# A transformer layer: sparse attention, gated linear recurrence, and feed-forward

A Trainium2 kernel in Tile, and a series of changes to it. Each change is traced through the code, then its result is given.

The kernel splits operands into high and low float32r parts, a ring of SBUF slots feeds the weights' parts to PE, and each product of two split operands is a sum of three matmuls in PSUM. PE keeps its program order through `tc.manual_schedule`, while Tile schedules the other engines and makes all semaphores. Attention runs over four head pairs and eight blocks of 128 queries: `scores` computes near keys and far keys of the query's residue modulo 4, `turn` transposes the probabilities, and `values` accumulates four blocks in one PSUM bank. The `Fill` object places projection matmuls between these steps. The PSUM tags "mm", "t", "s" and "o" have two banks each, and a tile waits until an earlier tile of its tag has been read out.

## The inputs

The reference program's inputs, by name, type and shape:

~~~text
x: float32 [1, 1024, 1024]
norm1_g: float32 [1, 1024]
w_in: float32 [1, 1024, 3584]
attn_norm_g: float32 [1, 512]
hgrn_norm_g: float32 [1, 512]
hgrn_lb_logits: float32 [2, 512]
w_out: float32 [1, 1024, 1024]
norm2_g: float32 [1, 1024]
w_up: float32 [1, 1024, 5632]
conv_w: float32 [1, 3, 2816]
conv_b: float32 [1, 2816]
w_down: float32 [1, 2816, 1024]
final_norm_g: float32 [1024]
~~~

## The kernel

This version passes the check below. Parts that the changes do not touch are left out, as marked.

~~~python
import math
from contextlib import ExitStack
from itertools import islice
import concourse.bass as bass
import concourse.tile as tile
from concourse import mybir
from concourse._compat import with_exitstack
from concourse.masks import make_identity
F32 = mybir.dt.float32
F32R = mybir.dt.float32r
I32 = mybir.dt.int32
AF = mybir.ActivationFunctionType
ALU = mybir.AluOpType
PSUM = bass.MemoryType.PSUM
P = 128
SEQ = 1024
DM = 1024
NCT = DM // P
H2 = 512
NH = 8
DH = 64
NG = 4
NFF = 22
EPS = 1e-6
KS = 4
NPAIR = 10
BIG = 1e30
V_G1 = 0
V_AG = 8
V_HG = 12
V_LB = 16
V_G2 = 24
V_CW = 32
V_CB = V_CW + 3 * NFF
V_GF = V_CB + NFF
V_N = V_GF + 8
def f32(ap):
    return ap.bitcast(F32)
class Ring:
    def __init__(self, nc, pool, plan, tag="w", raws=5, depth=5, low=None):
        self.nc, self.pool, self.tag = nc, pool, tag
        self.RAWS, self.DEPTH, self.low = raws, depth, low or nc.gpsimd
        self.plan, self.at, self.live, self.n = list(plan), 0, {}, 0
        self.raws = 0
        self.aside = {}
        self.on_vector = ()
        self.order = self.pin = lambda ins: ins
        self.high = nc.scalar.copy
    def raw(self, src=None):
        t = self.pool.tile([P, H2], F32, tag=f"raw{self.tag}", name=f"raw{self.tag}{self.raws}", bufs=self.RAWS)
        self.raws += 1
        if src is not None:
            t = t[:, : src.shape[-1]]
            self.order(self.nc.sync.dma_start(t, src))
        return t
    def fill(self, count=99):
        while count and self.at < len(self.plan):
# ... lines 58 to 68 left out
            else:
                self.n += 1
                hi = self.pool.tile([P, H2], F32R, tag=f"{self.tag}hi", name=f"{self.tag}hi{i}", bufs=self.DEPTH)
                lo = self.pool.tile([P, H2], F32R, tag=f"{self.tag}lo", name=f"{self.tag}lo{i}", bufs=self.DEPTH)
# ... lines 73 to 76 left out
    def get(self, key):
        return self.live[key]
    def done(self, key):
        del self.live[key]
        self.n -= key not in self.aside
        self.fill()
class Mix:
    def __init__(self, nc, w):
        self.nc, self.w, self.g1 = nc, w, None
    def part(self, i):
        return self.w[:, H2 * i : H2 * (i + 1)]
    def a11(self, ring):
        self.g0, self.v0, self.v1 = (ring.raw(self.part(i)) for i in range(3))
        return self.g0
    def s1(self, ring):
        self.s = ring.raw()
        self.nc.vector.tensor_add(self.s, self.v0, self.v1)
        self.nc.vector.tensor_sub(self.v0, self.g0, self.v0)
        return self.s
    def s2(self, ring):
        self.nc.vector.tensor_sub(self.s, self.s, self.g0)
        return self.s
    def s3(self, ring):
        return self.v0
    def a12(self, ring):
        if self.g1 is None:
            self.g1 = ring.raw(self.part(3))
        return self.g1
    def s4(self, ring):
        self.nc.vector.tensor_sub(self.s, self.a12(ring), self.s)
        return self.s
    def a22(self, ring):
        return self.v1
class DownMix:
    def __init__(self, nc, pool, w, k, s, t, r, order):
        self.nc, self.pool, self.w, self.k, self.order = nc, pool, w, k, order
        self.s, self.t, self.r = s, t, r
    def load(self, f, i, t):
        self.order(self.nc.sync.dma_start(t, self.w[2 * self.k + f, :, i * H2 : (i + 1) * H2]))
        return t
    def a22(self, ring):
        self.s = self.load(1, 1, self.s)
        return self.s
    def s1(self, ring):
        self.load(0, 1, self.t)
        self.nc.vector.tensor_add(self.s, self.t, self.s)
        return self.s
    def a11(self, ring):
        self.load(0, 0, self.r)
        return self.r
    def s3(self, ring):
        self.nc.vector.tensor_sub(self.t, self.r, self.t)
        return self.t
    def s2(self, ring):
        self.nc.vector.tensor_sub(self.s, self.s, self.r)
        return self.s
    def a12(self, ring):
        self.load(1, 0, self.r)
        return self.r
    def s4(self, ring):
        self.nc.vector.tensor_sub(self.s, self.r, self.s)
        return self.s
class Fill:
    def __init__(self):
        self.q, self.credit = [], 0.0
    def add(self, *gens):
        self.q += gens
    def run(self, us=1e9):
        self.credit += us
        while self.q and self.credit > 0:
            c = next(self.q[0], None)
            if c is None:
                self.q.pop(0)
            else:
                self.credit -= c
        if us > 1e6:
            self.credit = 0.0
@with_exitstack
def hybrid_kernel(ctx: ExitStack, tc: tile.TileContext, xT, w_qk, w_tok, w_hg, w_out, w_up,
                  w_down, vecs, amask, hmask, out):
    nc = tc.nc
    PE, DVE, ACT, POOL = nc.tensor, nc.vector, nc.scalar, nc.gpsimd
    ctx.enter_context(tc.manual_schedule(engines={mybir.EngineType.PE}))
    def pool(name, side, **kw):
        return tc.tile_pool(name=name, bufs=1, side=side, reuse_waits="tile", **kw)
    cpool = ctx.enter_context(pool("const", "left"))
    ringp = ctx.enter_context(pool("ring", "left"))
    vec = cpool.tile([P, V_N], F32, name="vec")
    nc.scalar.dma_start(vec, vecs)
    ACT.preload_act_table_set("natural_log_exp_and_others")
    ones_r = cpool.tile([P, P], F32R, name="ones")
    ones = f32(ones_r)
    lb = cpool.tile([P, 96], F32, name="lb")
    epool = ctx.enter_context(pool("eps", "right"))
    eps_ = epool.tile([P, 120], F32, name="eps")
# ... lines 172 to 174 left out
    ident = rv.tile([P, P], F32, name="ident")
    R1T = rv.tile([P, P], F32, name="R1T")
# ... lines 177 to 182 left out
    def want(key, src):
        plan.append(((key, 0), src[:, 0:H2]))
        plan.append(((key, 1), src[:, H2 : 2 * H2]))
    def want_tok(key, g):
        for i in range(4):
            plan.append(((key, i), w_tok[g, i // 2, :, (i % 2) * H2 : (i % 2 + 1) * H2]))
    def want_iv(i):
        def piece(c):
            def load(ring):
                t = ring.raw()
                w = w_tok[2:4, c // 4, :, (c % 4) * 256 : (c % 4 + 1) * 256]
                ring.order(nc.sync.dma_start(t.rearrange("p (g n) -> p g n", g=2), w.rearrange("g p n -> p g n")))
                return t
            return load
        for c in range(NCT):
            plan.append(((("iv", i), c), piece(c)))
    def want_hg(kind, h):
        want((kind, h), w_hg[4 * {"hq": 0, "hf": 1, "hg": 2}[kind] + h])
# ... lines 201 to 216 left out
    HG = [(x, h, hf, hf == 1) for h in range(2) for x in ("hf", "hq", "hg") for hf in range(2)]
# ... lines 218 to 225 left out
    def out_order(hf, d):
        order = [(p, e) for p in range(2) for e in (d, d + 1)]
        return sorted(order, key=lambda x: x[1]) if (hf, d) == (0, 0) else order
    for hf in range(2):
        for d in range(0, NCT, 2):
            for part, e in out_order(hf, d):
                plan.append(((("out", hf, e), part), w_out[e, :, part * H2 : (part + 1) * H2]))
    def part(f, i):
        return w_up[f, :, H2 * i : H2 * (i + 1)]
    for f in range(NFF):
# ... lines 236 to 243 left out
    def col(j):
        return vec[:, j : j + 1]
    def rstd(y, t, ss, inv):
        ACT.activation(t, ss, AF.Ln, bias=epst, scale=inv)
        ACT.activation(y, t, AF.Exp, scale=-0.5)
        ACT.activation(t, y, AF.Square)
        DVE.scalar_tensor_tensor(t, ss, EPS / inv, t, op0=ALU.add, op1=ALU.mult)
        ACT.activation(t, t, AF.Identity, bias=onehalf, scale=-0.5 * inv)
        DVE.tensor_mul(y, t, y)
        return y
    def rstd_part(y, t, ss, inv):
        ACT.activation(t, ss, AF.Ln, bias=epst, scale=inv)
        ACT.activation(y, t, AF.Exp, scale=-0.5)
        ACT.activation(t, y, AF.Square)
        DVE.scalar_tensor_tensor(t, ss, EPS / inv, t, op0=ALU.add, op1=ALU.mult)
        DVE.scalar_tensor_tensor(y, t, -3.0 / inv, y, op0=ALU.add, op1=ALU.mult)
        return y
    def parts_of(x, tile):
        hi, lo = tile("hi"), tile("lo")
        ACT.copy(hi, x)
        DVE.tensor_sub(lo, x, f32(hi))
        return hi, lo
    def sum_parts(ps, parts):
        for i, x in enumerate(parts):
            PE.matmul(ps, ones_r, x, start=(i == 0), stop=(i == len(parts) - 1))
    def rtile(name, dt=F32):
        return rv.tile([P, H2], dt, tag="r", name=name, bufs=8)
    def vtile(shape, dt, name):
        return rv.tile(shape, dt, tag="v", name=name, bufs=2)
    u_cm = pool("u", "left")
    up_ = u_cm.__enter__()
    uhi = up_.tile([P, NCT, SEQ], F32R, name="uhi")
    ulo = up_.tile([P, NCT, SEQ], F32R, name="ulo")
    R1 = up_.tile([P, SEQ], F32, name="R1")
    ps1_cm = pool("ps1", "left", space=PSUM)
    ps1 = ps1_cm.__enter__()
    def bank(tag, name):
        return ps1.tile([P, H2], F32, tag=tag, name=name, bufs=2)
    at_cm = pool("at", "right")
    at = at_cm.__enter__()
    drv_cm = tc.tile_pool(name="drv", bufs=1, space=bass.MemoryType.DRAM)
    drv = drv_cm.__enter__()
    def aside(i):
        t = at.tile([P, 2, H2], F32R, tag="k0", name=f"tw{i}", bufs=2)
        return t[:, 0], t[:, 1]
    ring.aside = {(("qk", 1), i): aside for i in range(2)}
    ring.aside["a12", 1] = None
    warm = bank("mm", "warm")
    def busy(n):
        for _ in range(n):
            PE.matmul(warm[:, :P], ones, ones, start=True, stop=True)
    busy(8)
    between = {(("qk", 0), 0, 0): (4, 1), (("qk", 0), 0, 1): (2, 0)}
    pin = tc.keep_in_program_order
    xts = {hf: vtile([P, NCT, H2], F32, f"xt{hf}") for hf in range(2)}
    def load_x(hf, c):
        pin(nc.sync.dma_start(xts[hf][:, c], xT[c, :, halves[hf]]))
    sums = {}
    def scale_x(hf, c):
        t = halves[hf]
        x = xts[hf][:, c]
        pin(ACT.mul(uhi[:, c, t], x, col(V_G1 + c)))
        pin(DVE.scalar_tensor_tensor(ulo[:, c, t], x, col(V_G1 + c), f32(uhi[:, c, t]), op0=ALU.mult, op1=ALU.subtract))
    squares = {}
    def square_x(hf, c, order=lambda ins: ins):
        sq = squares[hf, c] = rtile(f"sq{hf}_{c}")
        order(ACT.activation(sq, xts[hf][:, c], AF.Square))
    def sum_x(hf, c, order=lambda ins: ins):
        if c == 1:
            sums[hf] = squares[hf, 0]
        order(DVE.tensor_add(sums[hf], sums[hf], squares[hf, c]))
    def rms1(hf):
        ss = bank("t", f"ss{hf}")
        PE.matmul(ss, ones, sums[hf], start=True, stop=True)
        st = bank("t", f"sst{hf}")
        for i in range(4):
            PE.matmul(st[:, i : i + 1], sums[hf][:, i * P : (i + 1) * P], ones[:, 0:1], start=True, stop=True)
        rstd(R1[:, halves[hf]], rtile(f"rt{hf}"), ss, 1.0 / DM)
        tm = rv.tile([P, 64], F32, name=f"rst{hf}")
        rstd(R1T[:, 4 * hf : 4 * hf + 4], tm[:, 0:4], st[:, 0:4], 1.0 / DM)
    ring.order = ring.pin = pin
    load_x(0, 0)
# ... lines 326 to 349 left out
    def dense(key, hf, evac, last, tag="mm"):
        t = halves[hf]
        ps = bank(tag, f"p{key}{hf}".translate({ord(x): "_" for x in "(', )"}))
        for c in range(NCT):
            hi, lo = ring.get((key, c // 4))
            s = slice((c % 4) * P, (c % 4 + 1) * P)
            b = between.get((key, hf, c), (0, 0))
            PE.matmul(ps, hi[:, s], uhi[:, c, t], start=(c == 0), stop=False)
            busy(b[0])
            PE.matmul(ps, hi[:, s], ulo[:, c, t], start=False, stop=False)
            PE.matmul(ps, lo[:, s], uhi[:, c, t], start=False, stop=(c == NCT - 1))
            busy(b[1])
            if last and c % 4 == 3:
                ring.done((key, c // 4))
            yield 0.65
        evac(ps)
    def tok(key, t, evac, last, tag="mm"):
        ps = bank(tag, f"p{key}_{t}")
        tk = slice(t * P, (t + 1) * P)
        for c in range(NCT):
            hi, lo = ring.get((key, c // 2))
            s = slice((c % 2) * 256, (c % 2 + 1) * 256)
            PE.matmul(ps[:, :256], uhi[:, c, tk], hi[:, s], start=(c == 0), stop=False)
            PE.matmul(ps[:, :256], uhi[:, c, tk], lo[:, s], start=False, stop=False)
            PE.matmul(ps[:, :256], ulo[:, c, tk], hi[:, s], start=False, stop=(c == NCT - 1))
            if last and c % 2 == 1:
                ring.done((key, c // 2))
            yield 0.33
        evac(t, ps)
    def two(kind, i, evac):
        key = f"{kind}_{i}"
        for e in range(2):
            o = bank("mm", f"p{key}_{e}")[:, :256]
            tk = slice((2 * i + e) * P, (2 * i + e + 1) * P)
            for c in range(NCT):
                hi, lo = ring.get((key, c // 2))
                s = slice((c % 2) * 256, (c % 2 + 1) * 256)
                PE.matmul(o, uhi[:, c, tk], hi[:, s], start=(c == 0), stop=False)
                PE.matmul(o, uhi[:, c, tk], lo[:, s], start=False, stop=False)
                PE.matmul(o, ulo[:, c, tk], hi[:, s], start=False, stop=(c == NCT - 1))
                if e and c % 2 == 1:
                    ring.done((key, c // 2))
                yield 0.33
            evac(2 * i + e, o)
    def tok_pair(i, evac, lag=2):
        ps = {}
        for k in range(NCT + lag):
            for e in range(2):
                c = k - e * lag
                if not 0 <= c < NCT:
                    continue
                if c == 0:
                    ps[e] = bank("mm", f"piv{i}_{e}")
                hi, lo = ring.get((("iv", i), c))
                tk = slice((2 * i + e) * P, (2 * i + e + 1) * P)
                PE.matmul(ps[e], uhi[:, c, tk], hi, start=(c == 0), stop=False)
                PE.matmul(ps[e], uhi[:, c, tk], lo, start=False, stop=False)
                PE.matmul(ps[e], ulo[:, c, tk], hi, start=False, stop=(c == NCT - 1))
                if e:
                    ring.done((("iv", i), c))
                yield 0.65
                if c == NCT - 1:
                    evac(2 * i + e, ps[e])
    fill = Fill()
    raw = {}
    iv = None
    if True:
        FAR, NEAR = 192, 256
        def by_residue(ap):
            return ap.rearrange("p (b l r) -> p b r l", l=32, r=4)
        def in_order(ap):
            return ap.rearrange("p (b r l) -> p b r l", l=32, r=4)
        nat = at.tile([P, SEQ], F32, tag="k0", name="nat", bufs=2)
        sel = at.tile([P, FAR + NEAR], F32, tag="P0", name="sel", bufs=2)
        mask = at.tile([P, FAR + NEAR], F32, name="mask")
        scratch = drv.tile([P, FAR + NEAR], F32, name="scratch")
        nat1 = at.tile([P, FAR + NEAR], F32, tag="P1", name="nat1", bufs=2)
        nc.sync.dma_start(nat1[:, 0:NEAR], amask[:, SEQ - NEAR :])
        nc.sync.dma_start(nat[0:32, 0:768], amask[0:P:4, 0:768])
        POOL.tensor_scalar(in_order(sel[:, FAR:]), by_residue(nat1[:, 0:NEAR]), DH ** 0.5, 0.0, op0=ALU.mult, op1=ALU.add)
        POOL.tensor_scalar(sel[0:32, 0:FAR], nat[0:32, 0:768:4], DH ** 0.5, 0.0, op0=ALU.mult, op1=ALU.add)
        nc.sync.dma_start(scratch[:, FAR:], sel[:, FAR:])
        nc.sync.dma_start(scratch[0:32, 0:FAR], sel[0:32, 0:FAR])
        for r in range(4):
            nc.sync.dma_start(mask[32 * r : 32 * r + 32, FAR:], scratch[r:P:4, FAR:])
            nc.sync.dma_start(mask[32 * r : 32 * r + 32, 0:FAR], scratch[0:32, 0:FAR])
        tri = [at.tile([P, 2, 2, P], F32, name=f"tri{i}") for i in range(2)]
        for t in tri:
            POOL.memset(t, 0.0)
        for v, n, inv in ((V_AG, 4, 1.0 / 512), (V_HG, 4, 1.0 / P), (V_G2, 8, 1.0 / DM), (V_GF, 8, 1.0 / DM)):
            pin(POOL.tensor_scalar(vec[:, v : v + n], vec[:, v : v + n], -0.5 * inv, 0.0, op0=ALU.mult, op1=ALU.add))
        qk = {}
        def qk_half(h, hf, last, tag="mm"):
            t = halves[hf]
            p, r0 = h // 2, 64 * (h % 2)
            def evac(ps):
                if p not in qk:
                    qk[p] = [at.tile([P, SEQ], F32, tag=x, name=f"{x}{p}", bufs=2) for x in ("qp", "kp")]
                qp, kp = qk[p]
                for dst, y in ((qp, slice(0, 64)), (kp, slice(64, 128))):
                    DVE.tensor_mul(in_order(dst[r0 : r0 + 64, t]), by_residue(ps[y]), by_residue(R1[y, t]))
            return dense(("qk", h), hf, evac, last, tag)
        def qk_block(h):
            return [qk_half(h, 0, False), qk_half(h, 1, True)]
        V = None
        vd = drv.tile([SEQ, NH * DH], F32, name="vd")
        def v_evac(g):
            def evac(t, ps):
                nonlocal V
                if V is None:
                    V = vtile([P, 8, NH, DH], F32, "V")
                x = at.tile([P, 256], F32, tag="vx", name=f"vx{g}_{t}", bufs=2)
                ACT.mul(x, ps[:, :256], R1T[:, t : t + 1])
                rows = vd[t * P : (t + 1) * P, 256 * g : 256 * g + 256]
                nc.scalar.dma_start(rows, x)
                dst = V[:, t, 4 * g : 4 * g + 4].rearrange("p h e -> p (h e)")
                for r in range(4):
                    nc.sync.dma_start(dst[32 * r : 32 * r + 32], rows.rearrange("(l r) e -> r l e", r=4)[r])
            return evac
        far_v = {}
        def load_far(p, kb):
            if kb == 0:
                far_v[p] = at.tile([P, 2, 4, P], F32, tag="vs", name=f"vs{p}", bufs=2)
            src = vd[H2 * kb : H2 * (kb + 1), P * p : P * (p + 1)]
            nc.sync.dma_start(far_v[p][:, kb], src.rearrange("(p r) e -> p r e", r=4))
        probs = {}
        def scores(p, b):
            qp, kp = qk[p]
            far = 32 * max(b - 1, 0)
            near = P if b == 0 else 2 * P
            k0 = (b + 1) * P - near
            n = far + near
            S = [bank("s", f"S{p}_{b}_{e}") for e in range(2)]
            rows = [slice(64 * e, 64 * e + 64) for e in range(2)]
            k4 = kp.rearrange("p (b r l) -> p r b l", r=4, l=32)
            for part in range(2 if far else 1):
                for r in range(4):
                    o = slice(32 * r, 32 * r + 32)
                    for e in range(2):
                        q = qp[rows[e], b * P + 32 * r : b * P + 32 * r + 32]
                        if part == 0:
                            PE.matmul(S[e][o, far:n], q, kp[rows[e], k0 : k0 + near], start=True, stop=True)
                        else:
                            PE.matmul(S[e][o, 0:far].rearrange("p (b l) -> p b l", l=32), q,
                                      k4[rows[e], r, 0 : b - 1], start=True, stop=True)
            m = mask[:, FAR - far :] if b else mask[:, FAR + P :]
            Ps = probs[p, b] = []
            for e in range(2):
                Pt = at.tile([P, FAR + NEAR], F32, tag=f"P{e}", name=f"P{p}_{b}_{e}", bufs=2)
                st = at.tile([P, 16], F32, tag="st", name=f"st{p}_{b}_{e}", bufs=8)
                DVE.tensor_tensor_reduce(Pt[:, :n], S[e][:, :n], m, -(DH ** -0.5), BIG * 3,
                                         op0=ALU.add, op1=ALU.min, accum_out=st[:, 0:1])
                ACT.activation(Pt[:, :n], Pt[:, :n], AF.Exp, bias=st[:, 0:1], scale=-1.0, accum_out=st[:, 2:3])
                DVE.reciprocal(st[:, 3:4], st[:, 2:3])
                POOL.tensor_scalar(Pt[:, :n], Pt[:, :n], st[:, 3:4], 1.0, op0=ALU.mult, op1=ALU.mult)
                Ps.append(Pt)
        near_t = {}
        far_t = None
        def turn(p, b):
            nonlocal far_t
            Ps = probs.pop((p, b))
            far = 32 * max(b - 1, 0)
            T = bank("t", f"Tn{p}_{b}").rearrange("p (e x q) -> p e x q", e=2, x=2)
            d = near_t[p, b] = at.tile([P, 2, 2, P], F32, tag="pl", name=f"pl{p}_{b}", bufs=5)
            x0 = 0 if b else 1
            for e in range(2):
                for x in range(x0, 2):
                    c = far + (x - x0) * P
                    PE.transpose(T[:, e, x], Ps[e][:, c : c + P], ident)
            ACT.copy(d[:, :, x0:], T[:, :, x0:])
            if not far:
                return
            T = bank("t", f"Tf{p}_{b}").rearrange("p (x e q) -> p x e q", e=2, x=2)
            parts = 1 + (far > P)
            for x in range(parts):
                for e in range(2):
                    PE.transpose(T[:, x, e], Ps[e][:, x * P : (x + 1) * P], ident)
            if b >= 4:
                if far_t is None:
                    far_t = at.tile([P, 2, 4, P], F32, tag="k0", name="far_t", bufs=2)
                    POOL.memset(far_t[96:P], 0.0)
                n = min(far, P)
                DVE.tensor_copy(far_t[0:n, :, b - 4], T[0:n, 0])
            if b % 4 >= 2:
                n = 32 * (b % 4 - 1)
                DVE.tensor_copy(tri[b // 4][0:n, :, b % 4 - 2], T[0:n, parts - 1])
        def values(p, hf):
            O = bank("o", f"O{p}_{hf}")
            v = far_v[p]
            O4 = O.rearrange("p (b q) -> p b q", b=4)
            rows = [slice(64 * e, 64 * e + 64) for e in range(2)]
            for i in range(4):
                b = 4 * hf + i
                t = near_t.pop((p, b))
                for x in (1, 0) if b else (1,):
                    for e in range(2):
                        PE.matmul(O4[rows[e], i], V[:, b - 1 + x, 2 * p + e], t[:, e, x], start=(i == 0 and x == 1), stop=False)
            for r in range(4):
                q = slice(32 * r, 32 * r + 32)
                if hf:
                    for e in range(2):
                        PE.matmul(O4[rows[e], :, q], v[:, 0, r, rows[e]], far_t[:, e, :, q], start=False, stop=False)
                for e in range(2):
                    PE.matmul(O4[rows[e], 2:, q], v[0:96, hf, r, rows[e]], tri[hf][0:96, e, :, q], start=False, stop=(r == 3))
            DVE.tensor_copy(raw[p, hf].rearrange("p (b l r) -> p b l r", l=32, r=4),
                            O.rearrange("p (b r l) -> p b l r", r=4, l=32))
        def iv_evac(t, ps):
            nonlocal iv
            if iv is None:
                iv = vtile([P, 8, 512], F32, "iv")
            ACT.mul(iv[:, t], ps, R1T[:, t : t + 1])
        all8 = range(8)
        v0 = [tok("V0", t, v_evac(0), t == 7, "mm" if t > 1 else "s") for t in all8]
# ... lines 563 to 576 left out
        for c in range(NCT):
            square_x(1, c)
            if c:
                sum_x(1, c)
        fill.add(*v0[:3])
        fill.run()
        ring.on_vector = ["V1_0"] + [(x, h) for x in ("hf", "hq", "hg") for h in range(NG)]
        ring.on_vector += [(("out", 1, d), i) for d in range(NCT) for i in range(2)]
        scores(0, 0)
        fill.add(v0[3])
        fill.run()
        load_far(0, 0)
        rms1(1)
        for c in range(4):
            for hf in range(2):
                raw[c, hf] = rtile(f"raw_{c}_{hf}")
        fill.add(v0[4])
        fill.run()
        for g in pairs[1]:
            next(g, None)
        ivs = [tok_pair(i, iv_evac) for i in range(4)]
        twos = [two("V1", i, v_evac(1)) for i in range(4)]
        beside = [(v0[5:] + qk_block(2) + qk_block(3) + twos[:2], 39.3),
                  (qk_block(4) + qk_block(5) + twos[2:], 31.4),
                  (qk_block(6) + qk_block(7) + ivs[:1], 31.2),
                  (ivs[1:], 31.2)]
        ends = []
        for p in range(NH // 2):
            work, us = beside[p]
            fill.add(*work)
            for b in range(8):
                while ends:
                    values(*ends.pop())
                s = 8 * p + b + 1
                if s < 32:
                    scores(s // 8, s % 8)
                fill.run(us / 16)
                if b == 3:
                    load_far(p, 1)
                turn(p, b)
                if b == 6 and p < 3:
                    load_far(p + 1, 0)
                if b == 7:
                    fill.run()
                else:
                    fill.run(us / 16)
                if b % 4 == 3:
                    ends.append((p, b // 4))
        values(*ends.pop())
    drv_cm.__exit__(None, None, None)
    at_cm.__exit__(None, None, None)
    mix_cm = pool("mix", "right")
    mix = mix_cm.__enter__()
    attn_lo = mix.tile([P, 4, SEQ], F32R, name="attn_lo")
    rec_hi0 = mix.tile([P, 4, H2], F32R, name="rec_hi0")
    def gtile(name, dt=F32):
        return mix.tile([P, H2], dt, tag="g", name=name, bufs=4)
# ... lines 634 to 636 left out
    with pool("hg", "right") as hg:
        hm = hg.tile([P, P], I32, name="hm")
        nc.sync.dma_start(hm, hmask)
        def ht(tag, nm, bufs=1):
            return hg.tile([P, H2], F32, tag=tag, name=nm, bufs=bufs)
        def sigmoid(dst, src):
            ACT.activation(dst, src, AF.Exp, scale=-1.0)
            ACT.activation(dst, dst, AF.Ln, bias=1.0)
            ACT.activation(dst, dst, AF.Exp, scale=-1.0)
        gate = {}
        def f_half(h, hf, last):
            def evac(ps):
                nm = f"{h}_{hf}"
                A, B = ht("A", "A" + nm, 2), ht("B", "B" + nm, 2)
                DVE.tensor_mul(A, ps, R1[:, halves[hf]])
                DVE.tensor_scalar_max(A, A, -40.0)
                sigmoid(A, A)
                DVE.tensor_scalar(B, A, lb[:, 2 * NG + h : 2 * NG + h + 1], lb[:, NG + h : NG + h + 1],
                                  op0=ALU.mult, op1=ALU.add)
                ACT.activation(A, A, AF.Ln, bias=lb[:, h : h + 1], scale=lb[:, NG + h : NG + h + 1])
                gate[h, hf] = [A, B]
            return dense(("hf", h), hf, evac, last)
        def q_half(h, hf, last):
            def evac(ps):
                nm = f"{h}_{hf}"
                E, F = ht("E", "E" + nm, 2), ht("F", "F" + nm)
                DVE.tensor_mul(E, ps, R1[:, halves[hf]])
                DVE.tensor_scalar_max(F, E, -40.0)
                sigmoid(F, F)
                DVE.tensor_mul(E, E, F)
                gate[h, hf].append(E)
            return dense(("hq", h), hf, evac, last)
        G = {}
        def g_half(h, hf, last):
            def evac(ps):
                nm = f"{h}_{hf}"
                g_, F = gtile("G" + nm) if h < 2 else rtile("G" + nm), ht("F", "Fg" + nm)
                DVE.tensor_mul(g_, ps, R1[:, halves[hf]])
                DVE.tensor_scalar_max(F, g_, -40.0)
                sigmoid(F, F)
                POOL.tensor_mul(g_, g_, F)
                G[h, hf] = g_
            return dense(("hg", h), hf, evac, last)
        def attn_norm(hf):
            t = halves[hf]
            acc, s2 = gtile(f"asq{hf}"), gtile(f"asq{hf}_s")
            ACT.activation(acc, raw[0, hf], AF.Square)
            for c in range(1, 4):
                ACT.activation(s2, raw[c, hf], AF.Square)
                DVE.tensor_add(acc, acc, s2)
            parts = parts_of(acc, lambda x: (attn_hi if x == "hi" else attn_lo)[:, 0, t])
            yield
            ss = bank("t", f"ass{hf}")
            sum_parts(ss, parts)
            R = rstd_part(acc, s2, ss, 1.0 / 512)
            yield
            for c in range(4):
                if c == 2:
                    yield
                a = raw[c, hf]
                DVE.scalar_tensor_tensor(a, a, col(V_AG + c), R, op0=ALU.mult, op1=ALU.mult)
                ACT.copy(attn_hi[:, c, t], a)
                DVE.tensor_sub(attn_lo[:, c, t], a, f32(attn_hi[:, c, t]))
            yield
        lg = vec[:, V_LB : V_LB + 2 * NG]
        tm = hg.tile([P, NG], F32, name="lb_m")
        e01 = hg.tile([P, 2 * NG], F32, name="lb_e")
        DVE.tensor_tensor(tm, lg[:, 0:NG], lg[:, NG : 2 * NG], op=ALU.max)
        DVE.tensor_sub(e01[:, 0:NG], lg[:, 0:NG], tm)
        DVE.tensor_sub(e01[:, NG : 2 * NG], lg[:, NG : 2 * NG], tm)
        ACT.activation(e01, e01, AF.Exp)
        DVE.tensor_add(tm, e01[:, 0:NG], e01[:, NG : 2 * NG])
        DVE.reciprocal(tm, tm)
        DVE.tensor_mul(lb[:, 0:NG], e01[:, 0:NG], tm)
        DVE.tensor_scalar(lb[:, NG : 2 * NG], lb[:, 0:NG], -1.0, 1.0, op0=ALU.mult, op1=ALU.add)
        DVE.tensor_scalar(lb[:, 2 * NG : 3 * NG], lb[:, 0:NG], 1.0, -1.0, op0=ALU.mult, op1=ALU.add)
        AT = hg.tile([P, 4, P], F32, name="AT")
        POOL.memset(AT, 0.0)
        state = {}
        def recur(h, hf):
            A, B, E = gate.pop((h, hf))
            nm = f"{h}_{hf}"
            C = ht("C", "C" + nm)
            C3 = C.rearrange("p (c t) -> p c t", c=4)
            for c in range(4):
                s = slice(c * P, (c + 1) * P)
                DVE.tensor_tensor_scan(C[:, s], ones, A[:, s], 0.0, op0=ALU.mult, op1=ALU.add)
            sm = hg.tile([P, 12], F32, tag="sm", name=f"sm{nm}", bufs=2)
            DVE.tensor_copy(sm[:, 0:4], C3[:, :, 63])
            DVE.tensor_copy(sm[:, 4:8], C3[:, :, 127])
            DVE.tensor_sub(sm[:, 8:12], sm[:, 4:8], sm[:, 0:4])
            ex = hg.tile([P, 12], F32, tag="ex", name=f"ex{nm}", bufs=2)
# ... lines 729 to 736 left out
            yield
            psA = bank("s", f"psA{nm}")
            psK = bank("t", f"psK{nm}")
            for c in range(4):
                s = slice(c * P, (c + 1) * P)
                PE.transpose(psK[:, s], B[:, s], ident)
            for c in range(4):
                s, s1, s2 = slice(c * P, (c + 1) * P), slice(c * P, c * P + 64), slice(c * P + 64, (c + 1) * P)
                PE.matmul(psA[0:64, s], B[:, s1], E[:, s], start=True, stop=True)
                PE.matmul(psA[64:128, s], B[:, s2], E[:, s2].unsqueeze(1).to_broadcast([P, 2, 64]), start=True, stop=True)
            kT = ht("kT", f"kT{nm}")
            ACT.copy(kT, psK)
            pA3 = psA.rearrange("p (c t) -> p c t", c=4)
            DVE.copy_predicated(AT, hm.unsqueeze(1).to_broadcast([P, 4, P]), pA3)
            yield
            psU = bank("s", f"psU{nm}")
            n = 3 if hf else 4
            for c in range(n):
                s = slice(c * P, (c + 1) * P)
                PE.matmul(psU[:, s], kT[:, s], iv[:, 4 * hf + c, h * P : (h + 1) * P], start=True, stop=True)
            U = ht("rs_m", f"U{nm}").rearrange("p (c t) -> p c t", c=4)
            DVE.tensor_mul(U[:, :n], psU[:, : n * P].rearrange("p (c v) -> p c v", c=n),
                           ex[:, 8 : 8 + n].unsqueeze(2).to_broadcast([P, n, P]))
            st = ht("rs_y", f"st{nm}").rearrange("p (c t) -> p c t", c=4)
            if hf:
                DVE.scalar_tensor_tensor(U[:, 0], state[h], ex[:, 4:5], U[:, 0], op0=ALU.mult, op1=ALU.add)
                DVE.tensor_scalar_mul(st[:, 0], state[h], ex[:, 0:1])
            for c in range(1, 4):
                if c < n:
                    DVE.scalar_tensor_tensor(U[:, c], U[:, c - 1], ex[:, 4 + c : 5 + c], U[:, c], op0=ALU.mult, op1=ALU.add)
                DVE.tensor_scalar_mul(st[:, c], U[:, c - 1], ex[:, c : c + 1])
            if hf == 0:
                state[h] = hg.tile([P, P], F32, tag="carry", name=f"carry{h}", bufs=2)
                POOL.tensor_copy(state[h], U[:, 3])
            yield
            psO = bank("o", f"psO{nm}")
            for c in range(4):
                s = slice(c * P, (c + 1) * P)
                no_state = hf == 0 and c == 0
                PE.matmul(psO[:, s], AT[:, c], iv[:, 4 * hf + c, h * P : (h + 1) * P], start=True, stop=no_state)
                if not no_state:
                    PE.matmul(psO[:, s], E[:, s], st[:, c], start=False, stop=True)
            sq, ss = ht("rs_m", f"hsq{nm}"), hg.tile([P, 12], F32, tag="sm", name=f"hss{nm}", bufs=2)
# ... lines 780 to 782 left out
            R = rstd_part(ss[:, 4:8], ss[:, 8:12], ss[:, 0:4], 1.0 / P)
# ... lines 784 to 795 left out
        def split_rec(hf):
            if hf == 1:
                rec_hi[1] = vtile([P, 4, H2], F32R, "rec_hi1")
            for h in range(NG):
                g_ = G.pop((h, hf))
                rec_lo[h, hf] = (gtile if hf else rtile)(f"rl{h}_{hf}", F32R)
                ACT.copy(rec_hi[hf][:, h], g_)
                DVE.tensor_sub(rec_lo[h, hf], g_, f32(rec_hi[hf][:, h]))
        def weave(chain, us, n, other=None, skip=0):
            for i, _ in enumerate(chain):
                fill.run(us / n)
                if other and i >= skip:
                    next(other, None)
            fill.run()
# ... lines 810 to 813 left out
        def rec_steps(h, hf):
            chain = iter(())
            def first():
                nonlocal chain
                chain = recur(h, hf)
                next(chain)
            yield first
            while True:
                yield lambda: next(chain, None)
# ... lines 823 to 832 left out
        def play(end):
            nonlocal done
            while steps and steps[0][0] < end:
                at, f = steps.pop(0)
                fill.run(5.2 * (at - done))
                done = at
                f()
            fill.run(5.2 * (end - done))
            done = end
# ... lines 842 to 846 left out
        h_ = hp.tile([P, NCT, SEQ], F32, name="h")
        op_cm = pool("op", "left")
        op = op_cm.__enter__()
        def otile(tag, name, bufs, dt=F32):
            return op.tile([P, H2], dt, tag=tag, name=name, bufs=bufs)
# ... lines 852 to 895 left out
    def norm2(hf):
# ... lines 897 to 902 left out
        else:
            y, tt = (n2p.tile([P, H2], F32, name=f"r2{x}_0") for x in "yt")
        R = rstd_part(y, tt, ss, 1.0 / DM)
        for c in range(NCT):
            if hf:
                uf = uf1[c] = atile(f"uf2_1_{c}")
            else:
                uf = n2p.tile([P, H2], F32, tag="uf", name=f"uf2_0_{c}", bufs=2)
# ... lines 911 to 915 left out
    def operand(hf, n, tag):
        hi = u2p[hf].tile([P, n, H2], F32R, tag=tag + "h", name=f"{tag}h{hf}")
        lo = u2p[hf].tile([P, n, H2], F32R, tag=tag + "l", name=f"{tag}l{hf}")
        return [(hi[:, c], lo[:, c]) for c in range(n)]
# ... lines 920 to 931 left out
    T = {x: operand(1, KS, f"T{x}") for x in (1, 2, 3)}
    OPS = ("B11", "B21", "B22", "T1", "T2", "T3", "T4")
    dram_cm = tc.tile_pool(name="acts", bufs=1, space=bass.MemoryType.DRAM)
    dram = dram_cm.__enter__()
    spill = {(x, k): dram.tile([P, H2], F32, name=f"sp{x}_{k}") for k in range(NPAIR) for x in OPS}
    spill |= {(f, hf): dram.tile([P, H2], F32, name=f"sp_{f}_{hf}") for f in range(2) for hf in range(2)}
# ... lines 938 to 940 left out
    def atile(name, dt=F32):
        return ff.tile([P, H2], dt, tag="a", name=name, bufs=10)
# ... lines 943 to 945 left out
    def prod(ps, key, rhs, start, stop, last):
        hi, lo = ring.get(key)
        for n, (bhi, blo) in enumerate(rhs):
            s = slice(n * P, (n + 1) * P)
            PE.matmul(ps, hi[:, s], bhi, start=(start and n == 0), stop=False)
            PE.matmul(ps, hi[:, s], blo, start=False, stop=False)
            PE.matmul(ps, lo[:, s], bhi, start=False, stop=(stop and n == len(rhs) - 1))
        if last:
            ring.done(key)
    def plain(f, which, hf, last, ps):
        for i, x in enumerate(("a11", "a12") if which == "g" else ("a21", "a22")):
            prod(ps, (x, f), u2[hf][i * KS : (i + 1) * KS], i == 0, i == 1, last)
    gates, acts = {}, {}
    def out_dma(key, x, order=lambda ins: ins):
        order(nc.scalar.dma_start(spill[key], x))
    def conv(f, hf, g, src, val, order=lambda ins: ins):
        gates[hf] = g
        cv = otile("cv", f"cv{f}_{hf}", 2)
        order(ACT.activation(cv, src, AF.Identity, bias=col(V_CB + f), scale=col(V_CW + 2 * NFF + f)))
        def tap(j, dst, x):
            DVE.scalar_tensor_tensor(dst, x, col(V_CW + j * NFF + f), dst, op0=ALU.mult, op1=ALU.add)
        tap(1, cv[:, 1:], g[:, : H2 - 1])
# ... lines 968 to 976 left out
    def pair_sums(k, order=lambda ins: ins):
        fa, fb = 2 * k + 2, 2 * k + 3
        a11, a12, a21, a22 = (acts.pop(x) for x in ((fa, 0), (fa, 1), (fb, 0), (fb, 1)))
        for key, x in (("B11", a11), ("B21", a21), ("B22", a22)):
            out_dma((key, k), x, order)
        t1, t2, t4 = (atile(f"t{x}_{k}") for x in (1, 2, 4))
        for key, x, a, b in (("T1", t1, a12, a11), ("T2", t2, a22, t1), ("T3", a12, a22, a12), ("T4", t4, a21, t2)):
            order(DVE.tensor_sub(x, a, b))
            out_dma((key, k), x, order)
            yield
    def gate(f, hf, pg):
        g = otile("g", f"g{f}_{hf}", 2)
        ACT.copy(g, pg)
        return g
    def plain_conv(f, hf, g, pv):
        conv(f, hf, g, g, lambda: pv)
    def split(pair, x):
        ACT.copy(pair[0], x)
        DVE.tensor_sub(pair[1], x, f32(pair[0]))
    uf1 = {}
    def sum_123(c):
        x12, x22 = uf1[c], uf1[KS + c]
        t3 = otile("wq"[c % 2], f"t3_{c}", 1)
        DVE.tensor_sub(t3, x22, x12)
        for part in b11[c]:
            DVE.tensor_sub(x12, x12, f32(part))
        split(T[1][c], x12)
        split(T[3][c], t3)
        DVE.tensor_sub(x22, x22, x12)
        split(T[2][c], x22)
    def sum_4(c):
        x12, x22 = uf1[c], uf1[KS + c]
        hi, lo = b21[c]
        DVE.tensor_sub(x12, f32(hi), x22)
        DVE.tensor_add(x12, x12, f32(lo))
# ... lines 1012 to 1036 left out
    def last_sums():
        for c in range(KS):
            sum_4(c)
            if c % 2:
                yield
        for c in range(KS):
            split(T[4][c], uf1[c])
        yield
    ps1_cm.__exit__(None, None, None)
    with pool("ps2", "left", space=PSUM) as ps2:
        def bank2(name):
            return ps2.tile([P, H2], F32, tag="u", name=name, bufs=8)
# ... lines 1049 to 1073 left out
            def end(order=lambda ins: ins):
                def val0():
                    order(DVE.tensor_add(u, ps[4], u))
                    return u
                conv(f, 0, g0, g0, val0, order)
                conv(f, 1, v, v, lambda: w, order)
# ... lines 1080 to 1093 left out
        X_ = dx.tile([P, 6, H2], F32, name="x")
        W01 = dx.tile([P, 8, H2], F32R, name="w01")
        STAGES = (("a22", "T4"), ("s1", "T1"), ("a11", "B11"), ("s3", "T3"), ("s2", "T2"), ("a12", "B21"),
                  ("s4", "B22"))
        r21, r11 = ([dw.tile([P, H2], F32, tag=x, name=f"{x}_{n}", bufs=NPAIR) for n in range(NPAIR)] for x in ("r21", "r11"))
        r22 = [dw.tile([P, H2], F32, tag="r22", name=f"r22_{n}", bufs=NPAIR) for n in range(NPAIR)]
# ... lines 1100 to 1122 left out
        X = [None] * KS
        late = []
        def h_at(i, j, d):
            return h_[:, KS * i + d, halves[j]]
        def add(i, j, d, x):
            DVE.tensor_add(h_at(i, j, d), x, h_at(i, j, d))
        def down_block(d, t, name):
# ... lines 1130 to 1189 left out
                def ttile(tag, name, bufs, dt=F32):
                    return otile(tags[tag][0], name, tags[tag][1], dt)
# ... lines 1192 to 1226 left out
        def ttile(tag, name, bufs, dt=F32):
            return tp.tile([P, H2], dt, tag=tag, name=name, bufs=bufs)
# ... lines 1229 to 1239 left out
_ARGS = ["xT", "w_qk", "w_tok", "w_hg", "w_out", "w_up", "w_down", "vecs", "amask", "hmask"]
# ... lines 1241 to 1246 left out
    def blocks(w, n):
        return c(w.reshape(8, P, n, P).transpose(2, 1, 0, 3)).reshape(n, P, 1024)
# ... lines 1249 to 1267 left out
def kernel(**inputs):
# ... lines 1269 to 1276 left out
    for name in _ARGS:
        v = lay[name]
        arrays[f"in_{name}_dram"] = v
        args.append(nc.dram_tensor(f"in_{name}_dram", v.shape, _mybir.dt.from_np(v.dtype), kind="ExternalInput").ap())
    args.append(nc.dram_tensor("out_0_dram", (8, P, SEQ), F32, kind="ExternalOutput").ap())
# ... lines 1282 to 1287 left out
~~~

## The check

Each version is built for the chip and then run in the instruction-level simulator with its race detector on. The run must end, and the outputs must be finite and agree with the reference within bounds. A version can fail by a data race (a PSUM bank conflict among them), a semaphore race, a deadlock, NaN or inf, wrong values, a read of memory that it has not written, or a refusal by the build. The simulator fills memory that was never written with NaN and refuses most reads of bytes that still belong to an earlier tile. Tile gives a tile its slot at its first write; tiles of one tag take their slots in the order in which the code first writes them, while other ready work may be reordered; a deadlock over slots is found when the kernel is built.

## Change 1, to the kernel above

~~~diff
--- before.py
+++ after.py
@@ -517,10 +517,10 @@
                     c = far + (x - x0) * P
                     PE.transpose(T[:, e, x], Ps[e][:, c : c + P], ident)
             ACT.copy(d[:, :, x0:], T[:, :, x0:])
-            if not far:
+            if not b:
                 return
             T = bank("t", f"Tf{p}_{b}").rearrange("p (x e q) -> p x e q", e=2, x=2)
-            parts = 1 + (far > P)
+            parts = 1 + (b > 4)
             for x in range(parts):
                 for e in range(2):
                     PE.transpose(T[:, x, e], Ps[e][:, x * P : (x + 1) * P], ident)
~~~

The change makes `turn` skip its second transpose group only for block 0 and take two parts from block 5 on, in place of the tests on `far`. Two things are to be checked: whether every column of `Ps[e]` transposed at blocks 1 and 5 has been written, and whether `T[0:n, parts - 1]` holds the far keys that `tri` needs at blocks 2, 3, 6 and 7.

`scores` uses `far = 32 * max(b - 1, 0)` and writes every `Pt` over `Pt[:, :n]` with `n = far + near`. At block 1, n is 0 + 256, and the new group has one part, so it transposes columns 0:128. At block 5, n is 128 + 256 = 384, and the two parts cover columns 0:256. Both ranges lie inside what was written. Block 1 meets neither `b >= 4` nor `b % 4 >= 2`, so its `Tf` has no reader and gives up its "t" slot when its own transposes end.

Blocks 2 and 3 get one part, so `T[0:n, 0]` holds columns 0:32 and 0:64, which equal their `far` of 32 and 64. Blocks 6 and 7 get two parts, so `T[0:n, 1]` holds columns 128:160 and 128:192, which end at their `far` of 160 and 192.

Block 4 still has one part and copies 96 rows into `far_t`. Block 5 copies 128 rows of part 0, and since 5 % 4 is 1 its second part is left unread. `tri` and `far_t` receive exactly their far keys.

Verdict: it passes the check.

Result: the version passed the check.

## Change 2, to the kernel above

This one passes the check and is taken as given; a later change starts from it.

~~~diff
--- before.py
+++ after.py
@@ -479,7 +479,7 @@
             near = P if b == 0 else 2 * P
             k0 = (b + 1) * P - near
             n = far + near
-            S = [bank("s", f"S{p}_{b}_{e}") for e in range(2)]
+            S = [bank(("to" if b % 2 and (p, b) > (0, 1) else "ss")[e], f"S{p}_{b}_{e}") for e in range(2)]
             rows = [slice(64 * e, 64 * e + 64) for e in range(2)]
             k4 = kp.rearrange("p (b r l) -> p r b l", r=4, l=32)
             for part in range(2 if far else 1):
@@ -580,7 +580,7 @@
                 sum_x(1, c)
         fill.add(*v0[:3])
         fill.run()
-        ring.on_vector = ["V1_0"] + [(x, h) for x in ("hf", "hq", "hg") for h in range(NG)]
+        ring.on_vector = [f"V1_{i}" for i in range(4)] + [("iv", i) for i in range(4)] + [(x, h) for x in ("hf", "hq", "hg") for h in range(NG)]
         ring.on_vector += [(("out", 1, d), i) for d in range(NCT) for i in range(2)]
         scores(0, 0)
         fill.add(v0[3])
~~~

## Change 3, to the kernel above

~~~diff
--- before.py
+++ after.py
@@ -479,7 +479,7 @@
             near = P if b == 0 else 2 * P
             k0 = (b + 1) * P - near
             n = far + near
-            S = [bank("s", f"S{p}_{b}_{e}") for e in range(2)]
+            S = [bank(("to" if b % 2 else "ss")[e], f"S{p}_{b}_{e}") for e in range(2)]
             rows = [slice(64 * e, 64 * e + 64) for e in range(2)]
             k4 = kp.rearrange("p (b r l) -> p r b l", r=4, l=32)
             for part in range(2 if far else 1):
~~~

The change places the two `S` tiles of every odd block under tags "t" and "o" and leaves those of even blocks under "s". Two things are to be checked: whether the `rms1` and `turn` tiles in "t" and the `S` tiles between them free their slots in PE program order, and whether `values` starts `O` correctly in an "o" bank that `S` used before.

`rms1(1)` writes `ss1` and `sst1` in "t", and `rstd` reads both on ACT and DVE. `S0_1_0` and `Tn0_0` follow, then `Tn0_1`, which needs `S0_1_0` reduced into the third tile of tag `P0`. The first tile there is `sel`, whose last readers are DMAs. For even b from 2, the order is S(b+1), Tn(b), Tf(b). Tf(b) needs the reduce of S(b+1) or the copy of Tn(b), and that reduce needs the `Pt` slot of block b - 1, read by a `turn` one iteration earlier on PE. `Tn` leaves by `ACT.copy` and `Tf` by DVE copies, so each wait points backwards.

Tag "o" receives `S0_1_1`, `S0_3_1`, `O0_0`, `S0_5_1`, `S0_7_1`, `O0_1`, and so on. In `values`, the products with i = 0 and x = 1 carry `start=True`, for rows 0:64 and then 64:128. The Trainium skill's PSUM page says such a matmul clears the written-bits of the whole 2 KiB bank on the quadrants it writes. The bits that `S` left are thus gone from all 512 columns before any product with `start=False`, which overwrites first and adds afterwards.

Verdict: it passes the check.

Result: the version passed the check.

## Change 4, on top of change 2

~~~diff
--- before.py
+++ after.py
@@ -458,13 +458,9 @@
                 nonlocal V
                 if V is None:
                     V = vtile([P, 8, NH, DH], F32, "V")
-                x = at.tile([P, 256], F32, tag="vx", name=f"vx{g}_{t}", bufs=2)
-                ACT.mul(x, ps[:, :256], R1T[:, t : t + 1])
-                rows = vd[t * P : (t + 1) * P, 256 * g : 256 * g + 256]
-                nc.scalar.dma_start(rows, x)
-                dst = V[:, t, 4 * g : 4 * g + 4].rearrange("p h e -> p (h e)")
-                for r in range(4):
-                    nc.sync.dma_start(dst[32 * r : 32 * r + 32], rows.rearrange("(l r) e -> r l e", r=4)[r])
+                dst = V[:, t, 4 * g : 4 * g + 4]
+                ACT.mul(dst, ps[:, :256].rearrange("p (h e) -> p h e", h=4), R1T[:, t : t + 1])
+                nc.scalar.dma_start(vd[t * P : (t + 1) * P, 256 * g : 256 * g + 256], dst)
             return evac
         far_v = {}
         def load_far(p, kb):
@@ -594,6 +590,7 @@
         fill.run()
         for g in pairs[1]:
             next(g, None)
+        scores(0, 1)
         ivs = [tok_pair(i, iv_evac) for i in range(4)]
         twos = [two("V1", i, v_evac(1)) for i in range(4)]
         beside = [(v0[5:] + qk_block(2) + qk_block(3) + twos[:2], 39.3),
@@ -604,24 +601,26 @@
         for p in range(NH // 2):
             work, us = beside[p]
             fill.add(*work)
-            for b in range(8):
-                while ends:
-                    values(*ends.pop())
-                s = 8 * p + b + 1
-                if s < 32:
-                    scores(s // 8, s % 8)
-                fill.run(us / 16)
-                if b == 3:
+            for j in range(4):
+                if p or j:
+                    while ends:
+                        values(*ends.pop())
+                    for b in range(2):
+                        scores(p, 2 * j + b)
+                fill.run(us / 8)
+                if j == 2:
                     load_far(p, 1)
-                turn(p, b)
-                if b == 6 and p < 3:
-                    load_far(p + 1, 0)
-                if b == 7:
+                turn(p, 2 * j)
+                fill.run(us / 12)
+                turn(p, 2 * j + 1)
+                if j == 3:
                     fill.run()
+                    if p < 3:
+                        load_far(p + 1, 0)
                 else:
-                    fill.run(us / 16)
-                if b % 4 == 3:
-                    ends.append((p, b // 4))
+                    fill.run(us / 24)
+                if j % 2:
+                    ends.append((p, j // 2))
         values(*ends.pop())
     drv_cm.__exit__(None, None, None)
     at_cm.__exit__(None, None, None)
~~~

The change writes `V` straight from PSUM instead of reloading it from `vd` in a permuted row order, and computes scores and turns two blocks at a time. Two things are to be checked: whether the rows of `V` follow the key order that `kp` gives the near columns of `Pt`, and whether the slots of `S`, `Pt` and `near_t` suffice for the paired order.

`qk_half` stores through `in_order(dst[r0 : r0 + 64, t])` from `by_residue(ps[y])`, so column 32r + l of a block in `kp` is token 4l + r. The near columns of `Pt` keep that order, and `turn` makes them the partitions of `near_t`. The removed reloads, `rows.rearrange("(l r) e -> r l e", r=4)[r]`, put token 4l + r at partition 32r + l of `V`. The new `ACT.mul(dst, ps[:, :256]...` keeps the partitions of the projection, so partition i is token i.

`values` contracts `V[:, b - 1 + x, 2 * p + e]` with `t[:, e, x]` over partitions. Partition 1 now pairs the weight of token 4 with the value of token 1. The orders agree only where 31r = 3l, at partitions 0 and 127. Every near product of all heads is affected; the far ones still read `vd` in token order.

The slots suffice: each `P0`/`P1` pair is freed by both turns of the step before, the `S` tiles leave by DVE reduces, and `near_t` holds four of five "pl" slots. The run ends with finite but wrong attention outputs.

Verdict: it gives wrong values.

Result: the version gave wrong values.

~~~text
output 0 (1, 1024, 1024): relative error 9.434e-01 (under 2e-2 is asked for); farthest at (0, 22, 271): 8.327290534973145 for -7.499237537384033
~~~

## Change 5, on top of change 3

~~~diff
--- before.py
+++ after.py
@@ -594,6 +594,7 @@
         fill.run()
         for g in pairs[1]:
             next(g, None)
+        scores(0, 1)
         ivs = [tok_pair(i, iv_evac) for i in range(4)]
         twos = [two("V1", i, v_evac(1)) for i in range(4)]
         beside = [(v0[5:] + qk_block(2) + qk_block(3) + twos[:2], 39.3),
@@ -604,24 +605,26 @@
         for p in range(NH // 2):
             work, us = beside[p]
             fill.add(*work)
-            for b in range(8):
-                while ends:
-                    values(*ends.pop())
-                s = 8 * p + b + 1
-                if s < 32:
-                    scores(s // 8, s % 8)
-                fill.run(us / 16)
-                if b == 3:
+            for j in range(4):
+                if p or j:
+                    while ends:
+                        values(*ends.pop())
+                    for b in range(2):
+                        scores(p, 2 * j + b)
+                fill.run(us / 8)
+                if j == 2:
                     load_far(p, 1)
-                turn(p, b)
-                if b == 6 and p < 3:
-                    load_far(p + 1, 0)
-                if b == 7:
+                turn(p, 2 * j)
+                fill.run(us / 12)
+                turn(p, 2 * j + 1)
+                if j == 3:
                     fill.run()
+                    if p < 3:
+                        load_far(p + 1, 0)
                 else:
-                    fill.run(us / 16)
-                if b % 4 == 3:
-                    ends.append((p, b // 4))
+                    fill.run(us / 24)
+                if j % 2:
+                    ends.append((p, j // 2))
         values(*ends.pop())
     drv_cm.__exit__(None, None, None)
     at_cm.__exit__(None, None, None)
~~~

The change issues `scores(0, 1)` before the loop and then handles blocks in pairs, with both scores ahead of both turns and `load_far(p + 1, 0)` after the last `fill.run()`. Two things are to be checked: whether the "s", "t", "o" and `P0`/`P1` slots free in the new PE order, and whether `vd` and `qk[p]` are written before `load_far` and `scores` read them.

Tag "t" now receives `ss1`, `sst1`, `S0_1_0`, `Tn0_0`, `Tn0_1`, `S0_3_0`, `Tn0_2`, `Tf0_2`, and so on, each emptied by ACT or DVE. `Tf0_2` needs `S0_3_0` reduced into `Pt` of block 3 or `Tn0_2` copied out. The blocks of step j reuse the two `P0` and `P1` slots of step j - 1, and both turns of that step stand ahead of the new scores on PE. From each step tag "s" receives only the two `S` tiles of the even block, and "o" one `S` tile of the odd block; `values` precedes `scores` and its `O` leaves by a DVE copy.

`scores(0, 1)` reads columns 0:256 of `qk[0]`, inside the 512 columns that the evacuations needed by `scores(0, 0)` write. For later pairs, `qk_block` work is queued one pair ahead and drained by `fill.run()` at j = 3. `load_far(0, 1)` needs `v0[5:]`, 3 × 8 × 0.33 = 7.92 of credit, and j = 0 alone grants 39.3 / 4 = 9.8. `load_far(2, 0)` needs `twos[:2]`, drained in pair 0, and `load_far(2, 1)` needs `twos[2:]`, drained in pair 1.

Verdict: it passes the check.

Result: the version passed the check.

## Change 6, on top of change 5

~~~diff
--- before.py
+++ after.py
@@ -517,10 +517,10 @@
                     c = far + (x - x0) * P
                     PE.transpose(T[:, e, x], Ps[e][:, c : c + P], ident)
             ACT.copy(d[:, :, x0:], T[:, :, x0:])
-            if not far:
+            if not b:
                 return
             T = bank("t", f"Tf{p}_{b}").rearrange("p (x e q) -> p x e q", e=2, x=2)
-            parts = 1 + (far > P)
+            parts = 1 + (b > 4)
             for x in range(parts):
                 for e in range(2):
                     PE.transpose(T[:, x, e], Ps[e][:, x * P : (x + 1) * P], ident)
~~~

In the paired-block version, the change makes `turn` test `b` rather than `far`, so block 1 also gets a `Tf` tile and block 5 a second part. Two things are to be checked: whether the `Ps[e]` columns transposed at blocks 1 and 5 have been written, and whether the extra `Tf` tile shares tag "t" with `Tn` and odd-block `S` tiles without blocking PE.

`scores` writes `Pt[:, :n]`, where n is 0 + 256 at block 1 and 128 + 256 = 384 at block 5. The group now made at block 1 has `parts` equal to 1 and reads columns 0:128. At block 5, `parts` is 2 and the reads cover columns 0:256. All of these columns hold probabilities. Block 1 passes neither `b >= 4` nor `b % 4 >= 2`, and block 5 copies only part 0, as 128 rows of `far_t`, because 5 % 4 is 1. The near columns transposed in addition reach no consumer.

Tag "t" has two slots and in pair 0 receives `S0_1_0`, `Tn0_0`, `Tn0_1`, `Tf0_1`, `S0_3_0`, `Tn0_2`. `Tf0_1` takes a slot once `ACT.copy` has read `Tn0_0`. `S0_3_0` likewise needs only the copy of `Tn0_1` or the release of `Tf0_1`. `Tf0_1` has no reader, so its release depends on its own two transposes, which PE issues before anything of step j = 1. `Tn0_2` then gets that slot or the one of `Tn0_1`. Every wait points to earlier PE work or to ACT and DVE reads that need no later PE work.

Verdict: it passes the check.

Result: the version passed the check.

## Change 7, on top of change 5

~~~diff
--- before.py
+++ after.py
@@ -439,6 +439,8 @@
         for v, n, inv in ((V_AG, 4, 1.0 / 512), (V_HG, 4, 1.0 / P), (V_G2, 8, 1.0 / DM), (V_GF, 8, 1.0 / DM)):
             pin(POOL.tensor_scalar(vec[:, v : v + n], vec[:, v : v + n], -0.5 * inv, 0.0, op0=ALU.mult, op1=ALU.add))
         qk = {}
+        def by_residue(ap):
+            return ap.rearrange("p (b l r) -> p b r l", l=32, r=4)
         def qk_half(h, hf, last, tag="mm"):
             t = halves[hf]
             p, r0 = h // 2, 64 * (h % 2)
@@ -446,8 +448,9 @@
                 if p not in qk:
                     qk[p] = [at.tile([P, SEQ], F32, tag=x, name=f"{x}{p}", bufs=2) for x in ("qp", "kp")]
                 qp, kp = qk[p]
-                for dst, y in ((qp, slice(0, 64)), (kp, slice(64, 128))):
-                    DVE.tensor_mul(in_order(dst[r0 : r0 + 64, t]), by_residue(ps[y]), by_residue(R1[y, t]))
+                q4 = qp[r0 : r0 + 64, t].rearrange("p (b r l) -> p b r l", r=4, l=32)
+                DVE.tensor_mul(q4, by_residue(ps[0:64]), by_residue(R1[0:64, t]))
+                DVE.tensor_mul(kp[r0 : r0 + 64, t], ps[64:128], R1[64:128, t])
             return dense(("qk", h), hf, evac, last, tag)
         def qk_block(h):
             return [qk_half(h, 0, False), qk_half(h, 1, True)]
@@ -479,7 +482,7 @@
             near = P if b == 0 else 2 * P
             k0 = (b + 1) * P - near
             n = far + near
-            S = [bank(("to" if b % 2 else "ss")[e], f"S{p}_{b}_{e}") for e in range(2)]
+            S = [bank(("to" if b % 2 and (p, b) > (0, 1) else "ss")[e], f"S{p}_{b}_{e}") for e in range(2)]
             rows = [slice(64 * e, 64 * e + 64) for e in range(2)]
             k4 = kp.rearrange("p (b r l) -> p r b l", r=4, l=32)
             for part in range(2 if far else 1):
@@ -580,7 +583,7 @@
                 sum_x(1, c)
         fill.add(*v0[:3])
         fill.run()
-        ring.on_vector = ["V1_0"] + [(x, h) for x in ("hf", "hq", "hg") for h in range(NG)]
+        ring.on_vector = [f"V1_{i}" for i in range(4)] + [("iv", i) for i in range(4)] + [(x, h) for x in ("hf", "hq", "hg") for h in range(NG)]
         ring.on_vector += [(("out", 1, d), i) for d in range(NCT) for i in range(2)]
         scores(0, 0)
         fill.add(v0[3])
~~~

The change writes `kp` in natural token order while `qp` stays grouped by residue, moves the `S` tiles of `scores(0, 1)` to tag "s", and extends `ring.on_vector`. Two things are to be checked: whether the column order of `kp` agrees with `k4`, `mask` and the rows of `V`, and whether the "s" slots free in time for `scores(0, 1)`.

The new line `DVE.tensor_mul(kp[r0 : r0 + 64, t], ps[64:128], R1[64:128, t])` makes column i of a block in `kp` token i. The near columns of `mask` still come from `in_order(sel[:, FAR:])` and `by_residue(nat1[:, 0:NEAR])`, so column 32r + l carries the mask of token 4l + r. The reduce adds the two column by column: column 1 is token 1 under the mask of token 4. `V` is still reloaded with token 4l + r at partition 32r + l, so the weight of token 1 multiplies the value of token 4.

The far part breaks too. `k4` takes 32 adjacent columns for residue `r`, now tokens 128b + 32r + l, while `load_far` with `"(p r) e -> p r e"` supplies tokens 128b + 4l + r. The repeated `by_residue` has the same body and changes nothing.

For "s", the tiles of `scores(0, 0)` leave by DVE reduces into free `Pt` slots, so `scores(0, 1)` can write. Nothing blocks and every operand is finite, so the run completes with keys, masks and values of different tokens combined, and the outputs are wrong.

Verdict: it gives wrong values.

Result: the version gave wrong values.

~~~text
output 0 (1, 1024, 1024): relative error 9.671e-01 (under 2e-2 is asked for); farthest at (0, 384, 154): -8.490138053894043 for 6.7808732986450195
~~~
